# A change to a kernel

A Trainium2 kernel in raw Bass. Each change is traced through the code before it is run; then its result is given, and at the end why.

## The inputs

From the reference program:

~~~python
D_MODEL = 1024
BATCH = 1
SEQ = 128
DEPTH = 1
DEC_BATCH = 1
DEC_SEQ = 1024
PAST_LEN = 256
GRID_W = 64
D_MIX = D_MODEL
POOL_W = D_MIX // 2
POOL_WINDOWS = (2, 4, 8, 16)
N_POOL_GROUPS = 4
POOL_GROUP_DIM = POOL_W // N_POOL_GROUPS
MLSTM_W = D_MIX - POOL_W
MLSTM_HEADS = 4
MLSTM_HEAD_DIM = MLSTM_W // MLSTM_HEADS
QK_CONV_W = 3
CHUNK = 64
D_FF = 2816
N_GATE_COLS = 4 * MLSTM_HEADS
IN_COLS = POOL_W + 4 * MLSTM_W + N_GATE_COLS
ALPHA = (2.0 * DEPTH) ** 0.25
BETA = (8.0 * DEPTH) ** -0.25
LN_EPS = 1e-5
kernel_name = 'hybrid_pool_mlstm_diffusion_step'
_drawn_inputs = setup_inputs
def setup_inputs(seed: int = 0) -> dict:
    key = jax.random.key(seed)
    ks = jax.random.split(key, 26)
    f32 = jnp.float32
    def nrm(k, shape, s):
        return jax.random.normal(k, shape, f32) * s
    H, DH = MLSTM_HEADS, MLSTM_HEAD_DIM
    gate_base = jnp.array([0.0, 3.0, 0.0, 3.0], f32)[None, :, None]
    return {
        'x_prompt': nrm(ks[0], (BATCH, SEQ, D_MODEL), 1.0),
        'x_sample': nrm(ks[1], (DEC_BATCH, DEC_SEQ, D_MODEL), 1.0),
        'c': nrm(ks[2], (DEC_BATCH, D_MODEL), 1.0),
        'state_C': nrm(ks[3], (DEC_BATCH, DEPTH, 2, H, DH, DH), DH ** -0.5),
        'state_n': nrm(ks[4], (DEC_BATCH, DEPTH, 2, H, DH), 0.5),
        'state_m': nrm(ks[5], (DEC_BATCH, DEPTH, 2, H), 1.0),
        'c_ctx': nrm(ks[6], (D_MODEL,), 1.0),
        'w_ada': nrm(ks[7], (DEPTH, D_MODEL, 6 * D_MODEL), D_MODEL ** -0.5),
        'b_ada': nrm(ks[8], (DEPTH, 6 * D_MODEL), 0.02),
        'w_in': nrm(ks[9], (DEPTH, D_MODEL, IN_COLS), D_MODEL ** -0.5),
        'b_gates': (gate_base + nrm(ks[10], (DEPTH, 4, H), 0.5)).reshape(DEPTH, N_GATE_COLS),
        'w_qk_conv': nrm(ks[11], (DEPTH, QK_CONV_W, 2 * MLSTM_W), QK_CONV_W ** -0.5),
        'hn_g': 1.0 + nrm(ks[12], (DEPTH, MLSTM_W), 0.05),
        'w_pool': nrm(ks[13], (DEPTH, N_POOL_GROUPS, POOL_GROUP_DIM, POOL_GROUP_DIM), POOL_GROUP_DIM ** -0.5),
        'pool_scale': 1.0 + nrm(ks[14], (DEPTH, POOL_W), 0.05),
        'w_out': nrm(ks[15], (DEPTH, D_MIX, D_MODEL), BETA * D_MIX ** -0.5),
        'ln1_g': 1.0 + nrm(ks[16], (DEPTH, D_MODEL), 0.05),
        'ln1_b': nrm(ks[17], (DEPTH, D_MODEL), 0.02),
        'w_up': nrm(ks[18], (DEPTH, D_MODEL, 2 * D_FF), D_MODEL ** -0.5),
        'w_dw': nrm(ks[19], (DEPTH, 3, 3, D_FF), 1.0 / 3.0),
        'b_dw': nrm(ks[20], (DEPTH, D_FF), 0.02),
        'w_down': nrm(ks[21], (DEPTH, D_FF, D_MODEL), BETA * D_FF ** -0.5),
        'ln2_g': 1.0 + nrm(ks[22], (DEPTH, D_MODEL), 0.05),
        'ln2_b': nrm(ks[23], (DEPTH, D_MODEL), 0.02),
    }
def setup_inputs(seed=0):
    import zlib
    import numpy as np
    out = dict(_drawn_inputs(seed))
    spreads = {}
    factors = {'state_C': 8.0,
     'state_n': 8.0,
     'state_m': 8.0,
     'hn_g': 8.0,
     'pool_scale': 4.685,
     'ln1_b': 2.748,
     'b_dw': 8.0,
     'ln2_b': 2.913}
    for name, (base, spread) in spreads.items():
        noise = np.random.default_rng([zlib.crc32(name.encode()), seed]).standard_normal(out[name].shape)
        drawn = base * np.exp(spread * noise) if base else spread * noise
        out[name] = __import__('jax').numpy.asarray(drawn.astype(out[name].dtype))
    for name, factor in factors.items():
        out[name] = (out[name] * factor).astype(out[name].dtype)
    return out
~~~

## The kernel

This version passes the check below. Parts that the changes do not touch are left out, as marked.

~~~python
import concourse.bass as bass
from concourse import mybir
import numpy as np
from contextlib import ExitStack
F32 = mybir.dt.float32
F32R = mybir.dt.float32r
ALU = mybir.AluOpType
ACT = mybir.ActivationFunctionType
P = 128
DM = 1024
KT = DM // P
LAT, CTX = 1024, 128
T = LAT + CTX
NT = T // P
LT = NT - 1
GN = 384
NG = T // GN
GT = GN // P
# ... lines 19 to 21 left out
FF = 2816
FT = FF // P
NGATE = 16
ALPHA = 2.0 ** 0.25
EPS = 1e-5
QK_SCALE = float(P) ** -0.5
UC = 512
RAWN = 4
NPROJ = 16
N_ACT_TAP = 6
U_LO = 28
U_C = 2 * NPROJ
U_OUT = U_C + 2 * H
# ... lines 35 to 40 stand in the diff
N_ADA1 = 2 * DM // AC
N_ADA = 6 * DM // AC
ADA1_RING = 6
ADA_AT = 2 * 6 * KT
NTAP = 9
# ... lines 46 to 57 left out
def layer(nc, x_prompt, x_sample, c, state_C, state_n, state_m, c_ctx, w_ada, b_ada, w_in, b_gates,
          w_qk_conv, hn_g, w_pool, pool_scale, w_out, ln1_g, ln1_b, w_up, w_dw, b_dw, w_down,
          ln2_g, ln2_b, inv_count, y_prompt, y_sample, new_C, new_n, new_m, scan_rows, gate_rows, pool_out, x1_rows):
    with ExitStack() as stack, nc.allow_non_contiguous_dma(reason="normaliser column of the state, stabiliser rows"):
        def sem(name):
            return stack.enter_context(nc.semaphore(name))
        top = [(nc.sbuf_base + 63) // 64 * 64]
        def place(name, shape, at=None, dt=F32):
            size = 4 * int(np.prod(shape[1:]))
            if at is None:
                at = top[0]
                top[0] = (at + size + 31) // 32 * 32
            return nc.alloc_sbuf_tensor_at(name, shape, dt, offset=(at + 31) // 32 * 32)
        raw = place("raw", [P, RAWN, UC])
        whi = place("whi", [P, 2, UC], dt=F32R)
        wlo = place("wlo", [P, 2, UC], dt=F32R)
# ... lines 74 to 78 left out
        neghalf = place("neghalf", [P, H, 1])
        one11 = place("one11", [P, 1])
        pick = place("pick", [P, 2, 2])
        stats = place("stats", [P, 4, 12])
        mv = place("mv", [P, 4, 2])
        rstd = place("rstd", [P, 4, 1])
# ... lines 85 to 117 left out
        top[0] = work_at + 16 * T
        cs_at = top[0]
        Cs = place("Cs", [P, 2, H, P + 1])
        tok = place("tok", [P, 3, P])
# ... lines 122 to 138 left out
        top[0] = tmp_at
# ... lines 140 to 149 left out
        top[0] = M0 + 2 * big
# ... lines 151 to 156 left out
        grows = place("grows", [P, 2, DM], top[0] - 4 * T)
        acc = place("acc", [P, T])
        hm2_at = top[0]
        hm2 = place("hm2", [P, KT, P])
        top[0] = hm2_at
        ushi = place("ushi", [P, 2, GN], dt=F32R)
        uslo = place("uslo", [P, 2, GN], dt=F32R)
        assert top[0] <= nc.sbuf_usable_end, (top[0], nc.sbuf_usable_end)
        u = place("u", [P, FT, T], M0)
        top[0] = M0 + 4 * FT * T
        zt = place("zt", [P, 4, DM])
# ... lines 168 to 174 stand in the diff
        dve_chain, act_chain, pool_chain = sem("dve_chain"), sem("act_chain"), sem("pool_chain")
        rows_in, rowsd_in, bg_in, wg_in = sem("rows_in"), sem("rowsd_in"), sem("bg_in"), sem("wg_in")
        inv_in, m0_in, wpl_in, cs_in = sem("inv_in"), sem("m0_in"), sem("wpl_in"), sem("cs_in")
# ... lines 178 to 185 left out
        var_ready, rstd_ready, xn_ready, pe_xT = sem("var_ready"), sem("rstd_ready"), sem("xn_ready"), sem("pe_xT")
# ... lines 187 to 195 left out
        both = range(2)
# ... lines 197 to 199 left out
        pe_s, p_ready, pe_kt, kw_ready = ([sem(f"{n}{d}") for d in both] for n in ("pe_s", "p_ready", "pe_kt", "kw_ready"))
        pe_num, num_used, pe_u, u_used = ([sem(f"{n}{d}") for d in both] for n in ("pe_num", "num_used", "pe_u", "u_used"))
# ... lines 202 to 205 left out
        mixhi_ready, mixlo_ready = sem("mixhi_ready"), sem("mixlo_ready")
        pe_grows, growT_ready, gate_out, grows_in, ln_in = (sem("pe_grows"), sem("growT_ready"), sem("gate_out"),
            sem("grows_in"), sem("ln_in"))
# ... lines 209 to 221 stand in the diff
            count = [0]
            def link(ins):
                count[0] += 1
                ins.then_inc(semaphore, 1)
                engine.wait_ge(semaphore, count[0])
            return link
        def x_rows(x_s, x_p, t):
            return x_s[0, t * P:(t + 1) * P, :] if t < LT else x_p[0, :, :]
        def who(t):
            return int(t >= LT)
        def bc(ap, shape):
            return ap.to_broadcast(shape)
        def times(b):
            return len(range(b, NT, 4))
        def grp(g):
            return slice(g * GN, (g + 1) * GN)
# ... lines 238 to 246 left out
        N_GM = NT - 2
        def out_bank(g, i):
            return (2 * GT * g + i) % 8
        def down_bank(g, i):
            return (2 * GT * g + i + 6) % 8
        def lo_ready(n):
            pool_mix, pool_up, dve_down = U_OUT - U_LO, (U_OUT + U_UP) // 2 - U_LO, (U_UP - U_OUT) // 2 + U_LO
            if n < U_LO:
                return wlo_dve, n + 1
            if n < U_OUT:
                return wlo_pool, n - U_LO + 1
            if n < U_UP:
# ... lines 259 to 266 stand in the diff
            if n >= RAWN:
                wait_lo(eng, n - RAWN)
        def h_bank(ck):
            return 5 if ck < LT else 7
        def raw_wait(eng, n):
            eng.wait_ge(raw_in[n % RAWN], 16 * (n // RAWN + 1))
# ... lines 273 to 275 left out
        def _(sp):
# ... lines 277 to 387 left out
            def load_out(n):
                wait_raw_free(sp, n)
                j = n - U_OUT
                k, half = (j // 2) % KT, j % 2
# ... lines 392 to 399 left out
            def load_x(t):
                if t >= 4:
                    sp.wait_ge(y_out[t % 4], 16 * (t // 4))
                    sp.wait_ge(tb_ready, t - 3)
                sp.dma_start(yt[:, t % 4, :], x_rows(x_sample, x_prompt, t)).then_inc(y_in[t % 4], 16)
# ... lines 405 to 414 stand in the diff
                    for d in both:
                        sp.wait_ge(pe_kt[d], NSTEP)
                        sp.wait_ge(pe_s[d], NSTEP)
                    row, vector = ((0, ln1_g), (1, ln1_b))[n - U_OUT - 5]
                    sp.dma_start(lnrows[:, row, :], vector[0].partition_broadcast(P)).then_inc(ln_in, 16)
                if n == U_OUT + 8:
# ... lines 421 to 427 stand in the diff
                    load_x(n - U_OUT - 12)
                if g >= 1:
# ... lines 430 to 443 left out
            def load_up(i, col):
                for q in range(4):
                    if i is None:
                        wait_raw_free(sp, U_UP + q)
                    else:
                        free, count = lo_ready(U_UP + q)
                        sp.wait_ge(free, 4 * i + (count - RAWN))
                    unit = up_v[:, (q % 2) * KT // 2:(q % 2 + 1) * KT // 2, bass.ds(col + (FF if q < 2 else 0), P)]
                    sp.dma_start(raw[:, q, :].rearrange("p (k n) -> p k n", k=KT // 2), unit).then_inc(raw_in[q], 16)
            load_up(None, 0)
            for t in range(NT - GT, NT):
# ... lines 455 to 504 stand in the diff
            mm = nc.tensor.matmul
            pe.wait_ge(ident_ready, 2)
# ... lines 507 to 822 left out
            def up_tile(i, first=False):
                for q in range(2 if first else 0, 4):
                    ready, count = lo_ready(U_UP + q)
                    pe.wait_ge(ready, 4 * i + count)
                    if q == 0:
                        pe.wait_ge(g_out, i)
                    if q == 2:
                        if first:
                            pe.wait_ge(g_out, 1)
                            pe.wait_ge(hm2_act, NT)
                        else:
                            pe.wait_ge(u_ready, i)
                    for g in range(NG):
                        for k in range(KT // 2):
                            kk = (q % 2) * KT // 2 + k
                            for a, b in ((whi, h2hi), (whi, h2lo), (wlo, h2hi)):
                                last = mm(ps[:, 3 * (q // 2) + g, 0:GN], a[:, q % 2, k * P:(k + 1) * P], b[:, kk, grp(g)],
                                          start=(kk == 0 and a is whi and b is h2hi), stop=(kk == KT - 1 and a is wlo))
                    last.then_inc(pe_unit, 1)
            pe.wait_ge(out_used, 2 * NT)
# ... lines 843 to 875 stand in the diff
            fn = nc.scalar.activation
            def hi(n):
                raw_wait(act, n)
                if n >= 2:
                    act.wait_ge(pe_unit, n - 1)
                fn(whi[:, n % 2, :], raw[:, n % RAWN, :], ACT.Copy).then_inc(whi_ready, 1)
            act.wait_ge(rows_in, 7 * 16)
            fn(rowsv[0:V_BADA, :], rowsv[0:V_BADA, :], ACT.Silu).then_inc(rows_silu, 1)
            act.wait_ge(pe_rows, 1)
            fn(colv[:, :], ps[:, 7, 0:NV], ACT.Copy).then_inc(cols_ready, 1)
            half = NTAP * FT // 2
# ... lines 887 to 1029 left out
            def up_tile(i, first=False, last_tile=False):
                for q in range(4):
                    m = q + 2
                    act.wait_ge(raw_in[m % 4], 16 * i + 16 * (U_UP // 4 + 1 + m // 4))
                    act.wait_ge(pe_unit, 4 * i + (U_UP + q + 1))
                    fn(whi[:, m % 2, :], raw[:, m % 4, :], ACT.Copy).then_inc(whi_ready, 1)
                    if q == 1:
                        g0 = 4 if first else 0
                        if not first:
                            act.wait_ge(conv_ready, i)
                        fn(gs[:, :].rearrange("p (g n) -> p g n", g=NG), ps[:, g0:g0 + 3, 0:GN], ACT.Copy).then_inc(g_out, 1)
                if not last_tile:
                    gelu(i)
            def gelu(i):
                act.wait_ge(conv_ready, 1 * i + 1)
                fn(acc[:, :], acc[:, :], ACT.Gelu_apprx_tanh, bias=taps[:, NTAP:NTAP + 1]).then_inc(gelu_ready, 1)
            up_tile(0, first=True)
# ... lines 1047 to 1076 stand in the diff
            nc.gpsimd.memset(ident[:, :], 0.0).then_inc(ident_ready, 1)
            pool.wait_ge(ident_ready, 1)
            nc.gpsimd.affine_select(out=ident[:, :], in_=ident[:, :], compare_op=ALU.not_equal, fill=1.0, base=0,
                                    pattern=[[-1, P]], channel_multiplier=1).then_inc(ident_ready, 1)
            def sub_hi(out, full, hi_part):
                return nc.gpsimd.tensor_tensor(out, full, hi_part.bitcast(F32), ALU.subtract)
# ... lines 1083 to 1092 left out
            tt = nc.gpsimd.tensor_tensor
# ... lines 1094 to 1143 left out
            def lo(n):
                pool.wait_ge(whi_ready, n + 1)
                sub_hi(wlo[:, n % 2, :], raw[:, n % RAWN, :], whi[:, n % 2, :]).then_inc(wlo_pool, 1)
# ... lines 1147 to 1168 left out
            for s in range(NSTEP):
# ... lines 1170 to 1179 left out
                for _ in range(n_fin):
                    pool.wait_ge(hvar_ready, fin + 1)
                    tt(rsh[:, fin % 2, :, :], mvh[:, fin % 2, :, 1:2], neghalf[:, :, :], ALU.pow).then_inc(hrstd_ready, 1)
# ... lines 1183 to 1186 left out
            pool.wait_ge(hvar_ready, fin + 1)
            tt(rsh[:, fin % 2, :, :], mvh[:, fin % 2, :, 1:2], neghalf[:, :, :], ALU.pow).then_inc(hrstd_ready, 1)
            def mix_lo(g):
# ... lines 1190 to 1197 stand in the diff
                sub_hi(h2lo[:, :, chunk(t)], hm2[:, :, :], h2hi[:, :, chunk(t)]).then_inc(h2lo_ready, 1)
            def gain_mult(buf, t, rows, count):
                pool.wait_ge(lnorm, count)
                tt(buf[:, t % 4, :], buf[:, t % 4, :], rows[:, 0, :], ALU.mult).then_inc(g_mult, 1)
            def gain_add(buf, t, rows, count, done):
                pool.wait_ge(g_mult, count)
                tt(buf[:, t % 4, :], buf[:, t % 4, :], rows[:, 1, :], ALU.add).then_inc(done, 1)
            for g in range(NG):
                if g == 1:
                    pool.wait_ge(ln_in, 32)
                j0, t0 = 2 * GT * (g - 1), GT * (g - 1)
# ... lines 1209 to 1225 left out
            j0, a, b = 2 * GT * (NG - 1), NT - 3, NT - 2
# ... lines 1227 to 1236 left out
            def up_tile(i):
                for q in range(4):
                    m = q + 2
                    pool.wait_ge(whi_ready, 4 * i + (U_UP + m + 1))
                    sub_hi(wlo[:, m % 2, :], raw[:, m % 4, :], whi[:, m % 2, :]).then_inc(wlo_pool, 1)
            with pool.Fori(0, FT - 1) as i:
# ... lines 1243 to 1290 stand in the diff
            v = nc.vector
            tt, tsc, stt = v.tensor_tensor, v.tensor_scalar, v.scalar_tensor_tensor
# ... lines 1293 to 1297 left out
            v.memset(neghalf[:, :, :], -0.5).then_inc(consts_ready, 1)
            def norm_stats(buf, slot, count, ready, load, load_count):
                dve.wait_ge(load, load_count)
                for b in range(2):
                    ins = v.bn_stats(stats[:, slot, 6 * b:6 * b + 6], buf[:, b * 512:(b + 1) * 512])
# ... lines 1303 to 1305 left out
            def normalise(out, buf, slot, ready, count):
                dve.wait_ge(ready, count)
                return tsc(out, buf, mv[:, slot, 0:1], rstd[:, slot, :], ALU.subtract, ALU.mult)
# ... lines 1309 to 1329 left out
            def lo(n):
                dve.wait_ge(whi_ready, n + 1)
                tt(wlo[:, n % 2, :], raw[:, n % RAWN, :], whi[:, n % 2, :].bitcast(F32), ALU.subtract).then_inc(wlo_dve, 1)
# ... lines 1333 to 1592 left out
            def residual(t, buf, tmp, rows, out_sem, out_count, used, before):
                g, i = t // GT, t % GT
                dve.wait_ge(y_in[t % 4], 16 * (t // 4 + 1 + before * times(t % 4)))
                for half in range(2):
                    dve.wait_ge(out_sem, out_count(g, i, half))
                    cols = slice(half * 512, (half + 1) * 512)
                    tt(tmp[:, cols], ps[:, (down_bank if before else out_bank)(g, 2 * i + half), :], rows[:, who(t), cols], ALU.mult).then_inc(used, 1)
                dve.wait_ge(used, 2 * (t + 1))
                link(stt(buf[:, t % 4, :], buf[:, t % 4, :], ALPHA, tmp[:, :], ALU.mult, ALU.add))
            def ln_stats(buf):
                slot = nst[0] % 4
                for b in range(2):
# ... lines 1605 to 1614 stand in the diff
                    dve.wait_ge(pe_yT, t // GT * GT)
                residual(t, yt, tb, grows, pe_unit, lambda g, i, half: U_OUT + (g + 1) * KT * 2, out_used, 0)
            def norm1(t):
                ln_norm(yt[:, t % 4, :], yt[:, t % 4, :], 2 * GT * (t // GT) + t % GT).then_inc(lnorm, 1)
            def stats2(t):
                dve.wait_ge(x1_ready, t + 1)
# ... lines 1621 to 1628 left out
            def gain_both(buf, t, rows, count, done):
                dve.wait_ge(lnorm, count)
                link(tt(buf[:, t % 4, :], buf[:, t % 4, :], rows[:, 0, :], ALU.mult))
                tt(buf[:, t % 4, :], buf[:, t % 4, :], rows[:, 1, :], ALU.add).then_inc(done, 1)
            for g in range(NG):
                if g == 1:
                    dve.wait_ge(grows_in, 32)
                a, b, c_ = (GT * (g - 1) + i for i in range(GT))
# ... lines 1637 to 1662 left out
            a, b, c_ = range(NT - GT, NT)
            dve.wait_ge(ln_in, 32)
            j0 = 2 * GT * (NG - 1)
# ... lines 1666 to 1687 left out
            norm_second(c_, 5)
            dve.wait_ge(h2lo_ready, c_)
            h2_lo(c_)
            lat3 = [x[:, 0:LAT].rearrange("p (r w) -> p r w", w=GRID_W) for x in (gs, acc)]
            others = [(dy, dx) for dx in (-1, 0, 1) for dy in (-1, 0, 1) if (dy, dx) != (0, 0)]
# ... lines 1693 to 1699 stand in the diff
                dve.wait_ge(g_out, i + 1)
                v.tensor_copy(taps[:, 0:NTAP], dwc[:, :].rearrange("p (t f) -> p t f", f=FT)[:, :, bass.ds(i, 1)])
                step(v.tensor_copy(taps[:, NTAP:NTAP + 1], colv[:, bass.ds(i + V_BDW, 1)]), 1)
                step(tsc(acc[:, :], gs[:, :], taps[:, 4:5], None, ALU.mult), 2)
                for m, (dy, dx) in enumerate(others):
# ... lines 1705 to 1708 left out
                for dx in (-1, 1):
                    co, ci = shifted(CTX, dx)
                    ins = stt(acc[:, LAT:T][:, co], gs[:, LAT:T][:, ci], taps[:, 4 + dx:5 + dx], acc[:, LAT:T][:, co],
                              ALU.mult, ALU.add)
                    if dx < 0:
# ... lines 1714 to 1721 stand in the diff
                   acc[:, :].rearrange("p (g n) -> p g n", g=NG), ps[:, 3:6, 0:GN], ALU.mult).then_inc(u_ready, 1)
            up_tile(0)
            for b in range(4):
# ... lines 1725 to 1776 stand in the diff
_OUTS = [(1, CTX, DM), (1, LAT, DM), (1, 1, 2, H, P, P), (1, 1, 2, H, P), (1, 1, 2, H)]
def inverse_counts():
# ... lines 1779 to 1794 left out
    args.append(nc.dram_tensor("gate_rows", (2, 2 * KT, P), F32).ap())
    args.append(nc.dram_tensor("pool_out", (2, P, H, T), F32).ap())
    args.append(nc.dram_tensor("x1_rows", (NT, P, DM), F32).ap())
# ... lines 1798 to 1800 left out
~~~

## The check

Each version is built for the chip and then run in the instruction-level simulator with its race detector on. The run must end, and the outputs must be finite and agree with the reference within bounds. A version can fail by a data race, a semaphore race, a deadlock, NaN or inf, wrong values, a read of memory that it has not written, or a refusal by the build. The simulator fills memory that was never written with NaN and refuses most reads of bytes that still belong to an earlier tile. The race detector takes semaphore waits and drains, with what follows from them, as order. Queue order serves between TensorE's matmuls and transposes, except in the row-tile case below; on another engine it does not order a compute instruction's write after an earlier compute instruction's read, whatever the distance. It also counts as data races, when nothing orders them, two engines on one PSUM bank and 32-partition quadrant, reads included; two matmuls from different row tiles of one tiling mode into one bank and quadrant; and two Pool instructions in which different Q7 cores both read or both write the same 16 partitions, the cores being counted from each operand's start partition. A wait on an engine's compute instruction covers its earlier compute instructions. Most reads of SBUF or PSUM bytes last written under another tensor's name are refused, padding included.

## Change 1, to the kernel above

~~~diff
--- before.py
+++ after.py
@@ -35,6 +35,9 @@
 U_UP = U_OUT + NG * KT * 2
 U_DOWN = U_UP + FT * 4
 U_END = U_DOWN + NG * FT * 2
+GU = 2 * FT
+DRING = 8
+USRING = 4
 V_C, V_CC, V_BADA, V_HN, V_PS, V_CONV, V_BDW, NV = 0, 8, 16, 64, 68, 72, 96, 118
 A_SH1, A_SC1, A_G1, A_SH2, A_SC2, A_G2 = (KT * i for i in range(6))
 AC = 256
@@ -168,7 +171,17 @@
         zb = place("zb", [P, DM])
         grows2 = place("grows2", [P, 2, DM])
         lnrows2 = place("lnrows2", [P, 2, DM])
-        assert top[0] <= hm2_at
+        dhi = place("dhi", [P, DRING - 2, UC], dt=F32R)
+        dlo = place("dlo", [P, DRING - 2, UC], dt=F32R)
+        ushi2 = place("ushi2", [P, 2, GN], dt=F32R)
+        uslo2 = place("uslo2", [P, 2, GN], dt=F32R)
+        assert top[0] <= hm2_at - 8 * T
+        def dslot(n):
+            slot = (n - U_DOWN) % DRING
+            return (whi[:, slot, :], wlo[:, slot, :]) if slot < 2 else (dhi[:, slot - 2, :], dlo[:, slot - 2, :])
+        def uslot(kt):
+            slot = kt % USRING
+            return (ushi[:, slot, :], uslo[:, slot, :]) if slot < 2 else (ushi2[:, slot - 2, :], uslo2[:, slot - 2, :])
         ps = stack.enter_context(nc.psum_tensor("ps", [P, 8, 512], F32))
         raw_in = [sem(f"raw_in{b}") for b in range(RAWN)]
         whi_ready, wlo_dve, wlo_pool, pe_unit = sem("whi_ready"), sem("wlo_dve"), sem("wlo_pool"), sem("pe_unit")
@@ -209,13 +222,13 @@
         y_in = [sem(f"y_in{b}") for b in range(4)]
         pe_out, out_used, t_added = sem("pe_out"), sem("out_used"), sem("t_added")
         g_mult = sem("g_mult")
-        lvar, lrstd, lnorm, x1_ready = sem("lvar"), sem("lrstd"), sem("lnorm"), sem("x1_ready")
+        lnorm, x1_ready = sem("lnorm"), sem("x1_ready")
         y_out = [sem(f"y_out{b}") for b in range(4)]
         tb_ready, pe_yT, hm2_act, h2hi_ready, h2lo_ready = (sem("tb_ready"), sem("pe_yT"), sem("hm2_act"),
             sem("h2hi_ready"), sem("h2lo_ready"))
         g_out, conv_step, conv_ready, gelu_ready, u_ready = (sem("g_out"), sem("conv_step"), sem("conv_ready"),
             sem("gelu_ready"), sem("u_ready"))
-        ushi_ready, uslo_ready = sem("ushi_ready"), sem("uslo_ready")
+        ushi_ready, uslo_ready, uslo_first, pe_zt = sem("ushi_ready"), sem("uslo_ready"), sem("uslo_first"), sem("pe_zt")
         ln2_in = sem("ln2_in")
         down_used, z_ready = sem("down_used"), sem("z_ready")
         def chain(engine, semaphore):
@@ -259,8 +272,13 @@
                 return (wlo_pool, pool_mix + (n - U_OUT) // 2 + 1) if n % 2 else (wlo_dve, U_LO + (n - U_OUT) // 2 + 1)
             if n < U_DOWN:
                 return wlo_pool, pool_up + n - U_UP + 1
-            return (wlo_pool, pool_up + U_DOWN - U_UP + (n - U_DOWN) // 2 + 1) if n % 2 else (
-                wlo_dve, dve_down + (n - U_DOWN) // 2 + 1)
+            return (wlo_pool, pool_up + n - U_UP + 1) if n < U_DOWN + 4 else (wlo_dve, dve_down + n - U_DOWN - 3)
+        def ulo_ready(kt):
+            return (uslo_first, kt + 1) if kt < USRING else (uslo_ready, kt - USRING + 1)
+        def load_gate_rows(eng, dst, g, done):
+            for w in range(2):
+                eng.dma_start(dst[:, w, :].rearrange("p (k f) -> p k f", f=P), gate_rows[g, w::2, :].partition_broadcast(P)
+                              ).then_inc(done, 16)
         def wait_lo(eng, n):
             eng.wait_ge(*lo_ready(n))
         def wait_raw_free(eng, n):
@@ -405,10 +423,6 @@
             def store_x1(t):
                 sp.wait_ge(x1_ready, t + 1)
                 sp.dma_start(x1_rows[t], yt[:, t % 4, :]).then_inc(y_out[t % 4], 16)
-            def load_gate_rows(dst, g, done):
-                for w in both:
-                    sp.dma_start(dst[:, w, :].rearrange("p (k f) -> p k f", f=P), gate_rows[g, w::2, :].partition_broadcast(P)
-                                 ).then_inc(done, 16)
             for n in range(U_OUT + RAWN, U_UP):
                 g, r = divmod(n - U_OUT, 2 * KT)
                 if n in (U_OUT + 5, U_OUT + 6):
@@ -421,7 +435,7 @@
                     for d in both:
                         sp.wait_ge(pe_u[d], 2 * NSTEP - 2)
                     sp.wait_ge(gate_out, 16)
-                    load_gate_rows(grows, 0, grows_in)
+                    load_gate_rows(sp, grows, 0, grows_in)
                 if n == U_OUT + 12:
                     sp.wait_ge(mixlo_ready, NG)
                 if U_OUT + 12 <= n < U_OUT + 12 + GT:
@@ -455,50 +469,51 @@
                 store_x1(t)
             with sp.Fori(0, FT - 1) as before:
                 load_up(before + 1, P * before + P)
-            first_pair = 0
-            def load_down(g, pair):
-                rows2 = [bass.ds(pair * 2 * P + b * P, P) for b in both]
-                for q in range(4):
-                    unit = w_down[0, rows2[q // 2], (q % 2) * UC:(q % 2 + 1) * UC]
-                    if g == 0 and pair is first_pair:
-                        wait_raw_free(sp, U_DOWN + q)
-                    else:
-                        free, count = lo_ready(U_DOWN + g * 2 * FT + q)
-                        sp.wait_ge(free, 2 * pair + (count - RAWN // 2))
-                    sp.dma_start(raw[:, q, :], unit).then_inc(raw_in[q], 16)
-            load_down(0, 0)
-            sp.wait_ge(pe_unit, U_DOWN)
-            load_gate_rows(grows2, 1, grows_in)
-            sp.dma_start(lnrows2[:, 0, :], ln2_g[0].partition_broadcast(P)).then_inc(ln2_in, 16)
-            sp.dma_start(lnrows2[:, 1, :], ln2_b[0].partition_broadcast(P)).then_inc(ln2_in, 16)
-            for b in range(4):
-                sp.wait_ge(y_out[b], 16 * times(b))
-            for t in range(GT):
+            def load_down(q, row, free, count):
+                sp.wait_ge(free, count)
+                sp.dma_start(raw[:, q, :], w_down[0, bass.ds(row, P), (q % 2) * UC:(q % 2 + 1) * UC]).then_inc(raw_in[q], 16)
+            def load_z(t):
+                sp.wait_ge(y_out[t % 4], 16 * (t // 4 + times(t % 4)))
                 sp.dma_start(zt[:, t % 4, :], x1_rows[t]).then_inc(y_in[t % 4], 16)
             def store_y(t):
                 sp.wait_ge(z_ready, t + 1)
                 sp.dma_start(x_rows(y_sample, y_prompt, t), zt[:, t % 4, :]).then_inc(y_out[t % 4], 16)
             for g in range(NG):
-                if g > 0:
-                    load_down(g, 0)
-                with sp.Fori(1, 9) as pair:
-                    load_down(g, pair)
-                if g > 0:
-                    for i in range(GT - 1):
-                        store_y((g - 1) * GT + i)
-                    for i in range(GT):
-                        t = g * GT + i
-                        if t >= 4:
-                            sp.wait_ge(y_out[t % 4], 16 * (t // 4 + times(t % 4)))
-                        sp.dma_start(zt[:, t % 4, :], x1_rows[t]).then_inc(y_in[t % 4], 16)
-                with sp.Fori(9, FT // 2) as pair:
-                    load_down(g, pair)
-                if g > 0:
-                    store_y(g * GT - 1)
-            for i in range(GT):
-                store_y((NG - 1) * GT + i)
+                peeled = 8 if g == 0 else 0
+                for r in range(peeled):
+                    load_down(r % 4, r // 2 * P, *lo_ready(U_DOWN + r - RAWN))
+                for first, last in ((2, 4), (4, 6), (6, 8), (8, FT // 2)) if g == 0 else ((0, 5), (5, 6), (6, 8), (8, FT // 2)):
+                    with sp.Fori(first, last) as pair:
+                        for q in range(4):
+                            free, count = lo_ready(U_DOWN + g * GU + 8 + q)
+                            load_down(q, pair * (2 * P) + q // 2 * P, free, 4 * pair + (count - 8 - RAWN))
+                    if g == 0:
+                        if last == 4:
+                            load_gate_rows(sp, grows2, 1, grows_in)
+                        if last == 6:
+                            for row, vector in enumerate((ln2_g, ln2_b)):
+                                sp.dma_start(lnrows2[:, row, :], vector[0].partition_broadcast(P)).then_inc(ln2_in, 16)
+                        if last == 8:
+                            for t in range(4):
+                                load_z(t)
+                    else:
+                        if last == 5:
+                            store_y(g * GT - 3)
+                            store_y(g * GT - 2)
+                        if last == 6:
+                            store_y(g * GT - 1)
+                        if last == 8:
+                            for t in range(4, 4 + GT) if g == 1 else range(4 + GT, NT):
+                                load_z(t)
+            for t in range(NT - GT, NT - 1):
+                store_y(t)
+            for half in range(2):
+                cols = slice(half * DM // 2, (half + 1) * DM // 2)
+                sp.wait_ge(z_ready, NT + half)
+                sp.dma_start(x_rows(y_sample, y_prompt, NT - 1)[:, cols], zt[:, (NT - 1) % 4, cols]
+                             ).then_inc(y_out[(NT - 1) % 4], 16)
             for b in range(4):
-                sp.wait_ge(y_out[b], 16 * 2 * times(b))
+                sp.wait_ge(y_out[b], 16 * (2 * times(b) + (b == (NT - 1) % 4)))
             sp.wait_ge(state_out, 96)
         @block.tensor
         def _(pe):
@@ -843,33 +858,77 @@
             up_tile(0, first=True)
             with pe.Fori(1, FT) as i:
                 up_tile(i)
-            def down_pair(g, pair, first=False, final_pair=False):
-                for q in range(4):
-                    ready, count = lo_ready(U_DOWN + g * 2 * FT + q)
-                    pe.wait_ge(ready, 2 * pair + count)
-                    if q % 2 == 0:
-                        pe.wait_ge(uslo_ready, 2 * pair + (g * FT + q // 2 + 1))
+            def down_mms(g, i, q_bank, kt_slot, n_slot, start, stop):
+                hi_w, lo_w = dslot(n_slot)
+                hi_u, lo_u = uslot(kt_slot)
+                tok = slice(i * P, (i + 1) * P)
+                out = ps[:, down_bank(g, 2 * i + q_bank), :]
+                mm(out, hi_u[:, tok], hi_w, start=start, stop=False)
+                mm(out, hi_u[:, tok], lo_w, start=False, stop=False)
+                return mm(out, lo_u[:, tok], hi_w, start=False, stop=stop)
+            for g in range(NG):
+                n0, kt0 = U_DOWN + g * GU, g * FT
+                if g == 0:
                     for i in range(GT):
-                        bank = down_bank(g, 2 * i + q % 2)
-                        if first and q < 2:
-                            if g >= 1:
-                                before = 2 * GT * g + 2 * i + q % 2 - 8
-                                if before >= 0:
-                                    pe.wait_ge(down_used, before + 1)
-                            elif bank == 3:
-                                pe.wait_ge(u_ready, FT)
-                            elif bank == 0:
-                                pe.wait_ge(g_out, FT)
-                        for a, b in ((ushi, whi), (ushi, wlo), (uslo, whi)):
-                            last = mm(ps[:, bank, :], a[:, q // 2, i * P:(i + 1) * P], b[:, q % 2, :],
-                                      start=(first and q < 2 and a is ushi and b is whi),
-                                      stop=(final_pair and q >= 2 and a is uslo))
-                    last.then_inc(pe_unit, 1)
-            for g in range(NG):
-                down_pair(g, 0, first=True)
-                with pe.Fori(1, FT // 2 - 1) as pair:
-                    down_pair(g, pair)
-                down_pair(g, FT // 2 - 1, final_pair=True)
+                        if i == 1:
+                            pe.wait_ge(g_out, FT)
+                        if i == 2:
+                            pe.wait_ge(u_ready, FT)
+                        for r in range(4):
+                            if i == 0:
+                                pe.wait_ge(*lo_ready(n0 + r))
+                                if r % 2 == 0:
+                                    pe.wait_ge(*ulo_ready(kt0 + r // 2))
+                            last = down_mms(g, i, r % 2, kt0 + r // 2, n0 + r, r < 2, False)
+                            if i == GT - 1:
+                                last.then_inc(pe_unit, 1)
+                else:
+                    for r in range(4):
+                        pe.wait_ge(*lo_ready(n0 + r))
+                        if r % 2 == 0:
+                            pe.wait_ge(*ulo_ready(kt0 + r // 2))
+                        for i in range(GT):
+                            if r < 2 and GT * g + i >= 4:
+                                pe.wait_ge(down_used, GT * g + i - 3)
+                            last = down_mms(g, i, r % 2, kt0 + r // 2, n0 + r, r < 2, False)
+                        last.then_inc(pe_unit, 1)
+                def double(step):
+                    for j in range(8):
+                        r = 4 + j
+                        ready, count = lo_ready(n0 + 12 + j)
+                        pe.wait_ge(ready, 8 * step + (count - 8))
+                        if j % 2 == 0:
+                            ready, count = ulo_ready(kt0 + 6 + j // 2)
+                            pe.wait_ge(ready, 4 * step + (count - 4))
+                        for i in range(GT):
+                            last = down_mms(g, i, r % 2, kt0 + r // 2, n0 + r, False, False)
+                        last.then_inc(pe_unit, 1)
+                if g == 0:
+                    for j in range(8):
+                        r = 4 + j
+                        pe.wait_ge(*lo_ready(n0 + r))
+                        if j % 2 == 0:
+                            pe.wait_ge(*ulo_ready(kt0 + r // 2))
+                        for i in range(GT):
+                            last = down_mms(g, i, r % 2, kt0 + r // 2, n0 + r, False, False)
+                        last.then_inc(pe_unit, 1)
+                with pe.Fori(1 if g == 0 else 0, 4) as step:
+                    double(step)
+                for i in range(GT):
+                    very_last = g == NG - 1 and i == GT - 1
+                    rs = range(GU - 8, GU)
+                    for r in sorted(rs, key=lambda r: r % 2) if very_last else rs:
+                        if i == 0:
+                            pe.wait_ge(*lo_ready(n0 + r))
+                            if r % 2 == 0:
+                                pe.wait_ge(*ulo_ready(kt0 + r // 2))
+                        last = down_mms(g, i, r % 2, kt0 + r // 2, n0 + r, False, r >= GU - 2)
+                        if very_last and r >= GU - 2:
+                            last.then_inc(pe_zt, 1)
+                        elif i == GT - 1 and not very_last:
+                            last.then_inc(pe_unit, 1)
+                    if i < GT - 1:
+                        last.then_inc(pe_zt, 1)
         @block.scalar
         def _(act):
             link = chain(act, act_chain)
@@ -1047,30 +1106,36 @@
             with act.Fori(1, FT - 1) as i:
                 up_tile(i)
             up_tile(FT - 1, last_tile=True)
-            def down_pair(g, pair, last_pair=False):
-                base = U_DOWN + g * 2 * FT
-                for q in range(4):
-                    if not (last_pair and g == NG - 1 and q >= 2):
-                        m = q + 2
-                        act.wait_ge(raw_in[m % 4], 16 * pair + 16 * (base // 4 + 1 + m // 4))
-                        act.wait_ge(pe_unit, 4 * pair + (base + q + 1))
-                        fn(whi[:, m % 2, :], raw[:, m % 4, :], ACT.Copy).then_inc(whi_ready, 1)
-                    if q % 2 == 1:
-                        if last_pair:
-                            if g < NG - 1:
-                                fn(ushi[:, q // 2, :], u[:, q // 2, grp(g + 1)], ACT.Copy).then_inc(ushi_ready, 1)
-                        else:
-                            fn(ushi[:, q // 2, :], u[:, bass.ds(2 * pair + (2 + q // 2), 1), grp(g)], ACT.Copy
-                               ).then_inc(ushi_ready, 1)
+            def down_hi(n, m):
+                act.wait_ge(raw_in[m], 16 * (n // RAWN + 1))
+                act.wait_ge(pe_unit, max(U_DOWN, n - DRING + 1))
+                fn(dslot(n)[0], raw[:, m, :], ACT.Copy).then_inc(whi_ready, 1)
+            def us_hi(g, kt, slot):
+                fn(uslot(slot)[0], u[:, kt, grp(g)], ACT.Copy).then_inc(ushi_ready, 1)
             for b in range(2):
-                fn(ushi[:, b, :], u[:, b, grp(0)], ACT.Copy).then_inc(ushi_ready, 1)
+                us_hi(0, b, b)
+            down_hi(U_DOWN + 2, 2)
+            down_hi(U_DOWN + 3, 3)
+            us_hi(0, 2, 2)
+            us_hi(0, 3, 3)
             gelu(FT - 1)
+            for r in range(4, 8):
+                down_hi(U_DOWN + r, r % 4)
             act.wait_ge(u_ready, FT)
             for g in range(NG):
-                down_pair(g, 0)
-                with act.Fori(1, FT // 2 - 1) as pair:
-                    down_pair(g, pair)
-                down_pair(g, FT // 2 - 1, last_pair=True)
+                n0, kt0 = U_DOWN + g * GU, g * FT
+                for r in range(8, 12) if g == 0 else range(4):
+                    down_hi(n0 + r, r % 4)
+                    if r % 2:
+                        us_hi(g, r // 2, kt0 + r // 2)
+                with act.Fori(1 if g == 0 else 0, 5) as step:
+                    for j in range(8):
+                        r = 4 + j
+                        act.wait_ge(raw_in[r % 4], 32 * step + 16 * ((n0 + r) // 4 + 1))
+                        act.wait_ge(pe_unit, 8 * step + (n0 + r - DRING + 1))
+                        fn(dslot(n0 + r)[0], raw[:, r % 4, :], ACT.Copy).then_inc(whi_ready, 1)
+                        if r % 2:
+                            fn(uslot(kt0 + r // 2)[0], u[:, bass.ds(4 * step + r // 2, 1), grp(g)], ACT.Copy).then_inc(ushi_ready, 1)
         @block.gpsimd
         def _(pool):
             link = chain(pool, pool_chain)
@@ -1190,8 +1255,8 @@
                 pool.wait_ge(mixhi_ready, g + 1)
                 sub_hi(mixlo[:, H:2 * H, grp(g)], qk[:, 0:H, grp(g)], mixhi[:, H:2 * H, grp(g)]).then_inc(mixlo_ready, 1)
             def rstd_ln(j):
-                pool.wait_ge(lvar, j + 1)
-                tt(rstd[:, j % 4, :], mv[:, j % 4, 1:2], neghalf[:, 0, :], ALU.pow).then_inc(lrstd, 1)
+                pool.wait_ge(var_ready, NT + j + 1)
+                tt(rstd[:, j % 4, :], mv[:, j % 4, 1:2], neghalf[:, 0, :], ALU.pow).then_inc(rstd_ready, 1)
             def h2_lo(t):
                 pool.wait_ge(h2hi_ready, t + 1)
                 pool.wait_ge(h2lo_ready, t)
@@ -1243,48 +1308,24 @@
                 up_tile(i)
             lo(U_DOWN - 2)
             lo(U_DOWN - 1)
-            lo(U_DOWN + 1)
-            def down_pair(g, pair, last_pair=False):
-                base = U_DOWN + g * 2 * FT
-                for q in (1, 3):
-                    if not (last_pair and g == NG - 1 and q >= 2):
-                        m = q + 2
-                        pool.wait_ge(whi_ready, 4 * pair + (base + m + 1))
-                        sub_hi(wlo[:, m % 2, :], raw[:, m % 4, :], whi[:, m % 2, :]).then_inc(wlo_pool, 1)
-                    if not (last_pair and g == NG - 1):
-                        pool.wait_ge(ushi_ready, 2 * pair + (g * FT + 2 + q // 2 + 1))
-                        src = u[:, q // 2, grp(g + 1)] if last_pair else u[:, bass.ds(2 * pair + (2 + q // 2), 1), grp(g)]
-                        sub_hi(uslo[:, q // 2, :], src, ushi[:, q // 2, :]).then_inc(uslo_ready, 1)
-            for b in range(2):
-                pool.wait_ge(ushi_ready, b + 1)
-                sub_hi(uslo[:, b, :], u[:, b, grp(0)], ushi[:, b, :]).then_inc(uslo_ready, 1)
-            for g in range(NG):
-                down_pair(g, 0)
-                down_pair(g, 1)
-                if g >= 1:
-                    for i in range(GT):
-                        rstd_ln(2 * NT + (g - 1) * GT + i)
-                down_pair(g, 2)
-                if g == 0:
-                    pool.wait_ge(ln2_in, 32)
-                    with pool.Fori(3, 9) as pair:
-                        down_pair(g, pair)
-                else:
-                    for i in range(GT):
-                        t = (g - 1) * GT + i
-                        down_pair(g, 3 + 2 * i)
-                        gain_mult(zt, t, lnrows2, NT + t + 1)
-                        down_pair(g, 4 + 2 * i)
-                        gain_add(zt, t, lnrows2, N_GM + t + 1, z_ready)
-                with pool.Fori(9, FT // 2 - 1) as pair:
-                    down_pair(g, pair)
-                down_pair(g, FT // 2 - 1, last_pair=True)
-            j0, a = 2 * NT + (NG - 1) * GT, NT - 3
-            rstd_ln(j0)
-            gain_mult(zt, a, lnrows2, NT + a + 1)
-            rstd_ln(j0 + 1)
-            gain_add(zt, a, lnrows2, N_GM + a + 1, z_ready)
-            rstd_ln(j0 + 2)
+            def down_lo(n, m):
+                pool.wait_ge(whi_ready, n + 1)
+                hi_w, lo_w = dslot(n)
+                sub_hi(lo_w, raw[:, m, :], hi_w).then_inc(wlo_pool, 1)
+            def us_lo(kt):
+                pool.wait_ge(ushi_ready, kt + 1)
+                hi_u, lo_u = uslot(kt)
+                sub_hi(lo_u, u[:, kt, grp(0)], hi_u).then_inc(uslo_first, 1)
+            down_lo(U_DOWN, 0)
+            down_lo(U_DOWN + 1, 1)
+            us_lo(0)
+            us_lo(1)
+            down_lo(U_DOWN + 2, 2)
+            down_lo(U_DOWN + 3, 3)
+            us_lo(2)
+            us_lo(3)
+            for t in range(NT):
+                rstd_ln(2 * NT + t)
         @block.vector
         def _(dve):
             link = chain(dve, dve_chain)
@@ -1605,10 +1646,10 @@
                     ins = v.bn_stats(stats[:, slot, 6 * b:6 * b + 6], buf[:, b * 512:(b + 1) * 512])
                 link(ins)
                 link(v.bn_aggr(mv[:, slot, :], stats[:, slot, :]))
-                tsc(mv[:, slot, 1:2], mv[:, slot, 1:2], EPS, None, ALU.add).then_inc(lvar, 1)
+                tsc(mv[:, slot, 1:2], mv[:, slot, 1:2], EPS, None, ALU.add).then_inc(var_ready, 1)
                 nst[0] += 1
             def ln_norm(out, buf, j):
-                return normalise(out, buf, j % 4, lrstd, j + 1)
+                return normalise(out, buf, j % 4, rstd_ready, NT + j + 1)
             dve.wait_ge(ada_b, 1)
             def res1(t):
                 if t >= 1:
@@ -1693,7 +1734,7 @@
             n_conv = len(others) + 3
             def shifted(n, d):
                 return slice(max(0, -d), n - max(0, d)), slice(max(0, d), n - max(0, -d))
-            def up_tile(i, last_tile=False):
+            def up_tile(i):
                 def step(ins, m):
                     ins.then_inc(conv_step, 1)
                     dve.wait_ge(conv_step, n_conv * i + m)
@@ -1714,8 +1755,6 @@
                         step(ins, n_conv)
                     else:
                         ins.then_inc(conv_ready, 1)
-                if last_tile:
-                    lo(U_DOWN)
                 dve.wait_ge(gelu_ready, i + 1)
                 dve.wait_ge(pe_unit, 4 * i + (U_UP + 4))
                 tt(u[:, bass.ds(i, 1), :].rearrange("p a (g n) -> p (a g) n", g=NG),
@@ -1725,52 +1764,93 @@
                 dve.wait_ge(y_out[b], 16 * times(b))
             with dve.Fori(1, FT - 1) as i:
                 up_tile(i)
-            up_tile(FT - 1, last_tile=True)
-            def res2(t):
-                residual(t, zt, zb, grows2, pe_unit, lambda g, i, half: U_DOWN + (g + 1) * 2 * FT - 1 + half, down_used, 1)
-            def norm3(t):
-                ln_norm(zt[:, t % 4, :], zt[:, t % 4, :], 2 * NT + t).then_inc(lnorm, 1)
-            def down_pair(g, pair, last_pair=False):
-                base = U_DOWN + g * 2 * FT
-                for m in (2, 4):
-                    if not (last_pair and g == NG - 1 and m >= 4):
-                        dve.wait_ge(whi_ready, 4 * pair + (base + m + 1))
-                        tt(wlo[:, m % 2, :], raw[:, m % 4, :], whi[:, m % 2, :].bitcast(F32), ALU.subtract).then_inc(wlo_dve, 1)
+            up_tile(FT - 1)
+            def res2(t, halves=1):
+                bank, wide = down_bank(t // GT, 2 * (t % GT)), DM // halves
+                dve.wait_ge(y_in[t % 4], 16 * (t // 4 + 1 + times(t % 4)))
+                for half in range(halves):
+                    g, i = t // GT, t % GT
+                    if i < GT - 1:
+                        dve.wait_ge(pe_zt, (GT - 1) * g + i + 1)
+                    elif g < NG - 1:
+                        dve.wait_ge(pe_unit, U_DOWN + (g + 1) * GU)
+                    else:
+                        dve.wait_ge(pe_zt, (GT - 1) * NG + half + 1)
+                    cols = slice(half * wide, (half + 1) * wide)
+                    src = ps[:, bank + half:bank + half + 2 // halves, :].rearrange("p a n -> p (a n)")
+                    tt(zb[:, cols], src, grows2[:, who(t), cols], ALU.mult).then_inc(down_used, 1)
+                    dve.wait_ge(down_used, t + 1 + half)
+                    link(stt(zt[:, t % 4, cols], zt[:, t % 4, cols], ALPHA, zb[:, cols], ALU.mult, ALU.add))
+                    if halves == 2:
+                        ins = v.bn_stats(stats[:, t % 4, 6 * half:6 * half + 6], zt[:, t % 4, cols])
+                        if half:
+                            link(ins)
+            def stats3(t):
+                ln_stats(zt[:, t % 4, :])
+            def gain3(t, halves=1):
+                slot, wide = (2 * NT + t) % 4, DM // halves
+                dve.wait_ge(rstd_ready, 3 * NT + t + 1)
+                for half in range(halves):
+                    z = zt[:, t % 4, half * wide:(half + 1) * wide]
+                    cols = slice(half * wide, (half + 1) * wide)
+                    link(stt(z, z, mv[:, slot, 0:1], lnrows2[:, 0, cols], ALU.subtract, ALU.mult))
+                    stt(z, z, rstd[:, slot, :], lnrows2[:, 1, cols], ALU.mult, ALU.add).then_inc(z_ready, 1)
+            def down_lo(n, m, count):
+                dve.wait_ge(whi_ready, count)
+                hi_w, lo_w = dslot(n)
+                tt(lo_w, raw[:, m, :], hi_w.bitcast(F32), ALU.subtract).then_inc(wlo_dve, 1)
+            def us_lo(slot, src, count):
+                dve.wait_ge(ushi_ready, count)
+                hi_u, lo_u = uslot(slot)
+                tt(lo_u, src, hi_u.bitcast(F32), ALU.subtract).then_inc(uslo_ready, 1)
+            def lo_pair(g, kt):
+                for r in (2 * kt, 2 * kt + 1):
+                    n = U_DOWN + g * GU + r
+                    down_lo(n, r % 4, n + 1)
+                if g or kt >= USRING:
+                    us_lo(g * FT + kt, u[:, kt, grp(g)], g * FT + kt + 1)
             for g in range(NG):
-                tiles = range((g - 1) * GT, g * GT)
+                a, b, c_ = range((g - 1) * GT, g * GT) if g else (0, 0, 0)
                 if g == 1:
                     dve.wait_ge(ln2_in, 32)
                     dve.wait_ge(grows_in, 64)
-                if g >= 1:
-                    res2(tiles[0])
-                    res2(tiles[1])
-                down_pair(g, 0)
-                if g >= 1:
-                    res2(tiles[2])
-                down_pair(g, 1)
-                if g >= 1:
-                    for t in tiles:
-                        ln_stats(zt[:, t % 4, :])
-                down_pair(g, 2)
-                if g >= 1:
-                    for t in tiles:
-                        norm3(t)
-                with dve.Fori(3, FT // 2 - 1) as pair:
-                    down_pair(g, pair)
-                down_pair(g, FT // 2 - 1, last_pair=True)
+                if g:
+                    for step, arg in ((res2, a), (stats3, a), (res2, b)):
+                        step(arg)
+                    lo_pair(g, 0)
+                    stats3(b)
+                    lo_pair(g, 1)
+                    gain3(a)
+                    res2(c_)
+                    lo_pair(g, 2)
+                    stats3(c_)
+                    lo_pair(g, 3)
+                    gain3(b)
+                    lo_pair(g, 4)
+                    lo_pair(g, 5)
+                    gain3(c_)
+                else:
+                    for kt in range(2, 6):
+                        lo_pair(g, kt)
+                with dve.Fori(1, 5) as step:
+                    for j in range(8):
+                        r = 4 + j
+                        n, kt = U_DOWN + g * GU + r, g * FT + r // 2
+                        down_lo(n, r % 4, 8 * step + (n + 1))
+                        if r % 2:
+                            us_lo(kt, u[:, bass.ds(4 * step + r // 2, 1), grp(g)].rearrange("p a n -> p (a n)"),
+                                  4 * step + (kt + 1))
             a, b, c_ = range(NT - GT, NT)
             res2(a)
-            ln_stats(zt[:, a % 4, :])
+            stats3(a)
             res2(b)
-            norm3(a)
-            ln_stats(zt[:, b % 4, :])
-            res2(c_)
-            norm3(b)
-            ln_stats(zt[:, c_ % 4, :])
-            dve.wait_ge(z_ready, b)
-            gain_both(zt, b, lnrows2, NT + b + 1, z_ready)
-            norm3(c_)
-            gain_both(zt, c_, lnrows2, NT + c_ + 1, z_ready)
+            stats3(b)
+            gain3(a)
+            gain3(b)
+            res2(c_, halves=2)
+            link(v.bn_aggr(mv[:, (2 * NT + c_) % 4, :], stats[:, c_ % 4, :]))
+            tsc(mv[:, (2 * NT + c_) % 4, 1:2], mv[:, (2 * NT + c_) % 4, 1:2], EPS, None, ALU.add).then_inc(var_ready, 1)
+            gain3(c_, halves=2)
 _INS = ["x_prompt", "x_sample", "c", "state_C", "state_n", "state_m", "c_ctx", "w_ada", "b_ada", "w_in", "b_gates",
         "w_qk_conv", "hn_g", "w_pool", "pool_scale", "w_out", "ln1_g", "ln1_b", "w_up", "w_dw", "b_dw", "w_down",
         "ln2_g", "ln2_b"]
~~~

### Trace

1. Hunks in order.
- Constants GU=44, DRING=8, USRING=4.
- SBUF: dhi, dlo, ushi2, uslo2 after lnrows2, a tighter assert, and helpers `dslot`, `uslot`.
- Semaphores: lvar and lrstd go; uslo_first and pe_zt come.
- `lo_ready` down branch, `ulo_ready`, and `load_gate_rows` moved.
- SP: weight, zt, gate-row and y schedule.
- PE: down projection as peeled head, `double` loop and i-major tail.
- ACT: `down_hi`, `us_hi`.
- Pool: four lo units, four us_lo, nine rstd.
- DVE: every other lo, plus res2, stats3, gain3 and a halved last tile.

2. Numbers. U_OUT=40, U_UP=88, U_DOWN=176, U_END=308. T=1152, NT=9, FT=22. Since 176%8=0 and 44%8=4, unit n of group g=1 starts in slot 4. `dslot(n0+r)` is static with period 8, and each loop trip advances 8 units; `uslot` has period 4 and each trip advances 4 kt. The slots stay right in every trip.

3. Do the lo counts match their producers? pool_up=36, so n=176..179 ask wlo_pool 125..128. Pool emits `lo(U_DOWN-2)` and `lo(U_DOWN-1)` (123, 124), then four `down_lo`. For n=180 the rule gives wlo_dve 52+180-176-3=53. The DVE had 28+24=52, and its `lo(U_DOWN)` is removed. DVE then does kt 2..5 (n=180..187) and Fori(1,5) (188..219). Groups 1 and 2 do r=0..11 then 12..43. The counts are contiguous.

4. ACT. `up_tile(FT-1)` makes hi for 176 and 177 into whi slots 0 and 1, matching `dslot`. Then come 178, 179, 180..183, 184..187, and Fori steps 1..4 cover 188..219. Groups 1 and 2 do r=0..3, then steps 0..4 cover 4..43. The step-1 wait on pe_unit is 8+173=181=188-7, so unit 180 in that slot is consumed. The raw_in wait is 32 per step, two loads of a slot. ushi_ready gets 22 per group.

5. Can us_hi overwrite a ushi slot that PE still reads? Apart from group 0's first four fills, us_hi(kt) follows `down_hi` of r=2kt+1, which waited for relative pe_unit 2kt-6. That is exactly both units of kt-4. At a group change r=1 waits n0-6, the end of kt 18. In the tail, pe_unit rises only at i==2, after i=0 and i=1 have read the unit. DVE and Pool write lo slots only after whi_ready or ushi_ready, so they inherit the order.

6. Does the tail deadlock? r=36..43 must all be ready before any of their increments. ACT for r=43 needs relative count 36, given by `double` step 3. Eight weight slots and four u slots are just enough. In the last group pe_unit stops at 300, and n=307 needs 300.

7. SP. Peeled r=0..7 wait on lo of 172..179. At pair 2, q=0, the wait is 8+57-12=53, lo of 180, for r=8. In group 1, pair 0 waits on n0-4+q. Pairs 2..10 or 0..10 cover all rows. gelu(21) is preceded by hi of 178 and 179, whose loads need lo of 174 and 175, both from Pool without DVE's tile 21. No cycle there.

8. PE waits. double(0), j=0 in group 1 asks count(n0+12)-8, lo of n0+4. In group 0 step 1 asks for n=188, and kt=6 asks uslo_ready 3. kt 4 and 5 gave 1 and 2, and kt 0..3 use uslo_first from Pool. Each u semaphore has one producer.

9. PSUM. Tile t uses bank pair (t+3)%4: t=0 has 6,7; t=1 has 0,1; t=2 has 2,3; t=3 has 4,5. Banks 0..2 held gates (g_out FT waited at i=1) and 3..5 ups (u_ready FT at i=2). Tile t reuses pair t-4 and waits `down_used >= t-3`, one increment per tile before the last now. Tile 8 waits for 5, and DVE gives 4 and 5 with res2(3) and res2(4) before group 2's first lo. The Trainium skill's PSUM page makes it an error for two engines to access the same bank and quadrant at the same time. For the last tile DVE reads bank 6 after pe_zt 7 while PE finishes bank 7: different banks. The sort puts all even r first, so count 7 is right. The two-bank read is contiguous 4 KiB with one PSUM input.

10. New SBUF overlay. Is dhi written while h2 is read? `max(U_DOWN, ...)` holds ACT until all up matmuls are done; dlo, ushi2 and uslo2 follow through semaphores. zt and grows2 loads come after wlo_dve 53 or later, after DVE's last up tile. The buffers add 30,720 bytes, and the bound keeps them below the 8T bytes before hm2_at, which hold acc and apparently gs. The placement of M0, gs and dwc is left out, so the total cannot be formed.

11. Statistics. rstd_ln(18+t) waits var_ready 9+18+t+1, and gain3 waits rstd_ready 27+t+1. These agree if the first phase gives nine of each; those lines are left out, but one per tile is the visible pattern. For tile 8, stats slot 0 was last read by a linked bn_aggr of tile 6. mv slot 2 equals 26%4 for both engines, and tile 4's reads ended long before. Algebra: ((z-mean)*gain)*rstd+bias is right.

12. DVE self-order. The zb write in res2 follows a linked stt. The half-0 bn_stats is covered by the linked half-1 one. The gain3 second stt follows a link. down_used waits are t+1, and 9, 10 for tile 8.

13. zt traffic. load_z(0..3) waits for all x1 stores of the slot. Tiles 4..6 wait for stores 0..2 issued at group 1; 7 and 8 wait for 3 and 4. SP blocks in store_y only after pair 4, whose loads need DVE's Fori, hence after gain3(c_). z_ready ends at 10 and the SP halves wait 9 and 10. y_out[0] ends at 16*7, as asked.

14. Operand forms. ACT keeps a [P,1,384] input against a [P,384] output, a form also in the old code. DVE adds `.rearrange("p a n -> p (a n)")` on a slice whose a-step is 1152, with size 1. Merging a size-one dimension loses nothing, though the builder's treatment is not printed.

15. Weighing. No count, slot or bank disagrees. The riskiest new access is ACT's dhi write over the old h2 area, closed by `act.wait_ge(pe_unit, max(U_DOWN, n - DRING + 1))`. Remaining doubts are the unseen layout, the first-phase var_ready count and the size-one merge. The forecast is a pass.

Verdict before the run: it passes the check (chance of passing: 82 in 100).

### Result

The version passed the check. It also gave the right result on a Trainium2 chip.

## Why change 1 passed

A near version failed with a data race:

~~~text
RaceCondition: Single-core race (core 0)
READ(stats_60) without proper synchronization with prior op WRITE(stats_60) which is DVE instruction #1594, but this READ is only synchronized with DVE instructions through #1593.
Prior Instruction I-9753 : DVE BNStats wait:S[dve_chain]>=375 out=[dt.float32@stats_60_set+6:[[48, 128], [1, 6]]] in=[dt.float32@zt_133_set+512:[[4096, 128], [1, 512]]] 
Current Instruction I-9754 : DVE BNStatsAggregate out=[dt.float32@mv_61_set+4:[[8, 128], [1, 2]]] in=[dt.float32@stats_60_set:[[48, 128], [1, 12]]]  update:S[dve_chain]++1
~~~

From that version to this one:

~~~diff
--- before.py
+++ after.py
@@ -1783,5 +1783,7 @@
                     link(stt(zt[:, t % 4, cols], zt[:, t % 4, cols], ALPHA, zb[:, cols], ALU.mult, ALU.add))
                     if halves == 2:
-                        v.bn_stats(stats[:, t % 4, 6 * half:6 * half + 6], zt[:, t % 4, cols])
+                        ins = v.bn_stats(stats[:, t % 4, 6 * half:6 * half + 6], zt[:, t % 4, cols])
+                        if half:
+                            link(ins)
             def stats3(t):
                 ln_stats(zt[:, t % 4, :])
~~~

The change splits the last tile: `res2(c_, halves=2)` takes the normaliser statistics half by half, and a separate `bn_aggr` then reads all twelve columns of `stats`. In `ln_stats` the aggregate stands behind `link(ins)`. The new path needs its own wait, because the `link(stt(...))` before each `bn_stats` covers only earlier instructions.

Two lines supply it: `if half:` and `link(ins)`. The second `bn_stats` increments dve_chain and DVE waits for it. That wait also covers the first one.

The near version has no link there. Its message names the half-1 write: output `stats_60_set+6`, input `zt_133_set+512`, DVE #1594. I-9754 reads 12 columns but is synchronised only through #1593. The half-0 write is not the named pair; the linked `stt` of half 1 already covers it.

The deciding rule is in the message and the check: DVE queue order does not make a read safe after a write. The VectorE page agrees: its DRAIN does not make a same-engine read-after-write safe. On a chip the unlinked form risks stale statistics for the last tile; that was not run.

The ring buffers hold too. `act.wait_ge(pe_unit, max(U_DOWN, n - DRING + 1))` and, in the `act.Fori` loop, `act.wait_ge(pe_unit, 8 * step + (n0 + r - DRING + 1))` delay each slot's overwrite until PE has read it, and the first delays the overlay until the up projection ends.

The trace in hindsight. The forecast was right. Step 12 decided the place where the near version failed: "The half-0 bn_stats is covered by the linked half-1 one" is exact, since only `half == 1` reaches `link(ins)`. It did not spell out that the same link orders the half-1 write before `bn_aggr`.

Recounts agree: lo counts 125 to 128 and 53, pe_unit 181 and 300, 30,720 added bytes, z_ready 10 and y_out[0] 16*7.

Steps 10 and 11 rested on left-out lines (the layout, the first-phase var_ready count), and step 14 on a guess about the size-one merge. The pass settles that the space assert holds, that the waits are met and that the builder takes the merged operand.

To carry over. When a change unrolls a statistics routine into per-half `bn_stats` with a separate `bn_aggr`, check that DVE waits on the last `bn_stats` before the aggregate; a link on the instruction before that `bn_stats` does not cover it.
